# A change to a kernel

A Trainium2 kernel in raw Bass. Each change is traced through the code before it is run; then its result is given, and at the end why.

## The inputs

From the reference program:

~~~python
D_MODEL = 1024
BATCH = 1
SEQ = 256
DEPTH = 2
N_HEADS = 8
N_KV_HEADS = 2
HEAD_DIM = 64
ATTN_WIDTH = N_HEADS * HEAD_DIM
KV_WIDTH = N_KV_HEADS * HEAD_DIM
WINDOW = 128
ROT_DIM = HEAD_DIM // 4
ROPE_THETA = 500000.0
HGRN_HEADS = 4
HGRN_HEAD_DIM = 128
HGRN_WIDTH = HGRN_HEADS * HGRN_HEAD_DIM
CHUNK = 64
NORM_EPS = 1e-6
MASK_VALUE = -1e30
SPLITS = (ATTN_WIDTH, KV_WIDTH, KV_WIDTH, ATTN_WIDTH,
          HGRN_WIDTH, HGRN_WIDTH, HGRN_WIDTH, HGRN_WIDTH,
          D_MODEL, D_MODEL)
IN_WIDTH = 2 * ATTN_WIDTH + 2 * KV_WIDTH + 4 * HGRN_WIDTH + 2 * D_MODEL
N_MIXERS = 2
N_A = (DEPTH + 1) // 2
N_B = DEPTH // 2
A_HEADS = 16
A_QK_DIM = 64
A_V_DIM = 64
A_KV_RANK = 256
IDX_HEADS = 8
IDX_DIM = 64
TOPK_MAX = 256
A_SPLITS = [A_HEADS * A_QK_DIM,
            A_HEADS * A_QK_DIM + A_KV_RANK,
            A_HEADS * A_QK_DIM + A_KV_RANK + IDX_HEADS * IDX_DIM,
            A_HEADS * A_QK_DIM + A_KV_RANK + IDX_HEADS * IDX_DIM + IDX_DIM]
B_HEADS = 8
def setup_inputs(seed=0):
    out = dict(first_inputs(seed))
    for name, value in second_inputs(seed + 1).items():
        if name != "x":
            out[name + "_2"] = value
    return out
def setup_inputs(seed=0):
    import zlib
    import numpy as np
    out = dict(_drawn_inputs(seed))
    spreads = {}
    factors = {'norm_w': 3.656,
     'attn_sinks': 8.0,
     'hgrn_norm_w': 5.477,
     'lb_logits': 8.0,
     'ada_b_2': 3.616,
     'a_kv_norm_2': 8.0,
     'b_subln_2': 8.0}
    for name, (base, spread) in spreads.items():
        noise = np.random.default_rng([zlib.crc32(name.encode()), seed]).standard_normal(out[name].shape)
        drawn = base * np.exp(spread * noise) if base else spread * noise
        out[name] = __import__('jax').numpy.asarray(drawn.astype(out[name].dtype))
    for name, factor in factors.items():
        out[name] = (out[name] * factor).astype(out[name].dtype)
    return out
~~~

## The kernel

This version passes the check below. Parts that the changes do not touch are left out, as marked.

~~~python
from contextlib import ExitStack
import numpy as np
import concourse.bass as bass
from concourse import mybir
ALU = mybir.AluOpType
ACT = mybir.ActivationFunctionType
AX = mybir.AxisListType
F32 = mybir.dt.float32
F32R = mybir.dt.float32r
I32 = mybir.dt.int32
P = 128
T = 256
NT = T // P
D = 1024
KT = D // P
HD = 64
HALF = 512
# ... lines 18 to 24 left out
RING = 4
PARTS = 3
NBUCKET = 32
DIST = 3 * P - 1
# ... lines 29 to 53 left out
def build_program(nc, I, out):
    with ExitStack() as ctx:
# ... lines 56 to 58 left out
        def S(name):
            if name not in sems:
                sems[name] = ctx.enter_context(nc.semaphore(name))
            return sems[name]
        lin_ps = ctx.enter_context(nc.psum_tensor("lin_ps", [P, 4, HALF], F32))
        tmp_ps = ctx.enter_context(nc.psum_tensor("tmp_ps", [P, 4, HALF], F32))
        ring = sb("ring", [P, RING, 4, HALF])
        x = sb("x", [P, NT, D])
        whi = sb("whi", [P, PARTS, 2, HALF], F32R)
        wlo = sb("wlo", [P, PARTS, 2, HALF], F32R)
# ... lines 69 to 133 left out
        onehot, relvec = at(2, DIST)[0:NBUCKET + 1], at(2.5, DIST)[0:16]
# ... lines 135 to 138 left out
        kT = at(2, KT, T)
# ... lines 140 to 153 left out
        units, halves, halves_at = [], [], {}
        visits = []
        count = {}
        def bump(name, n=1):
            count[name] = count.get(name, 0) + n
            return count[name]
# ... lines 160 to 164 left out
            return S(f"lin_read{half}"), n + 1
# ... lines 166 to 171 stand in the diff
        block = ctx.enter_context(nc.Block())
        @block.tensor
        def _(pe):
            pending = [0]
            lin_last, lin_turns = [1], [0, 0]
            def unit(parts, split):
                n = len(units)
                landed = 16 * len(parts) + (units[n - RING]["landed"] if n >= RING else 0)
                units.append({"parts": parts, "landed": landed})
# ... lines 181 to 188 stand in the diff
                pe.wait_ge(S(f"w_landed{n % RING}"), units[n]["landed"])
                return ring[:, n % RING]
            def used(ins):
                n, pending[0] = pending[0], 0
                ins.then_inc(S("w_used"), n)
                value = bump("w_used", n)
                for u in units:
                    if "release" not in u:
                        u["release"] = (S("w_used"), value)
                return S("w_used"), value
            def take_halves(width, *parts):
# ... lines 200 to 206 stand in the diff
                ins.then_inc(S("half_used"), 1)
                value = bump("half_used")
                for name in names:
                    finished(name, (S("half_used"), value))
            def finished(name, event):
                done[name] = event
                halves_at[name] = count.get("half_used", 0), count.get("w_used", 0)
# ... lines 214 to 217 left out
            def operand_ready(first, second):
                pe.wait_ge(*first)
                rest.append(second)
            def operand(k0):
                if k0 and rest:
# ... lines 223 to 229 left out
            def close_tmp(ins, name):
                ins.then_inc(S("tmp_full"), 1)
                finished(name, (S("tmp_full"), bump("tmp_full")))
# ... lines 233 to 241 left out
            def product_tok(ps, src, k, i, hi, lo, first, last):
                xh, xl = (v[:, k, i * P:(i + 1) * P] for v in src)
                pe.matmul(ps, xh, hi, start=first, stop=False, skip_group_check=True)
                pe.matmul(ps, xh, lo, start=False, stop=False, skip_group_check=True)
                return pe.matmul(ps, xl, hi, start=False, stop=last, skip_group_check=True)
            def product_feat(ps, src, k, hi, lo, first, last):
                xh, xl = (v[:, k, :] for v in src)
                pe.matmul(ps, hi, xh, start=first, stop=False, skip_group_check=True)
# ... lines 250 to 252 left out
            def linear_part(name, w, c0, n, src, k0, kts=KT, k_src=0, half=None,
                            mid=None):
                if k0 == 0:
                    opened[name] = open_lin(name, half)
                ps = opened[name]
                operand(k0)
                for r, hi, lo in take_halves(n, (slice(0, n), win(w, c0, n, k0))):
                    for k in range(2):
                        kk = k0 + r + k
# ... lines 262 to 267 left out
            def linear_tok(name, w, c0, n, src, kts=KT, k_src=0):
                for k0 in range(0, kts, 4):
                    linear_part(name, w, c0, n, src, k0, kts, k_src)
            def feat_units(name, ps, w, c0, src):
                for k0 in (0, 4):
                    operand(k0)
                    for r, hi, lo in take_halves(HALF, (slice(0, HALF), win(w, c0, HALF, k0))):
                        for k in range(2):
                            kk = k0 + r + k
                            for c in range(4):
                                cols = slice(c * P, (c + 1) * P)
                                mm = product_feat(ps[:, c // 2, (c % 2) * T:(c % 2) * T + T], src, kk,
                                                  hi[:, k, cols], lo[:, k, cols], kk == 0 and c % 2 == 0,
# ... lines 281 to 377 left out
            close_tmp(pe.transpose(ps[:, 0, P:P + 5 + 8 * KT], stackB[:], ident[0:5 + 8 * KT, 0:5 + 8 * KT]), "cols")
            ps = open_tmp("relvec")
            pe.wait_ge(S("rel_landed"), 32)
            close_tmp(pe.matmul(ps[0:16, 0, 0:DIST], relT[:], onehot[:], start=True, stop=True), "relvec")
            quads_a = [(i, g) for i in range(NT) for g in range(2)]
            for L in range(2):
# ... lines 384 to 391 left out
                linear_feat(f"f{L}qh", w, QH0, hT)
                linear_tok(f"f{L}kv", w, K0, 256, hT)
                ada(2)
                linear_tok(f"f{L}q", w, Q0, HALF, hT)
                parts = [(c, first, k0) for c, first in
                         (("i", I0), ("z", Z0), ("g", G0), ("ga0", GA0), ("ga1", GA0 + HALF)) for k0 in (0, 4)]
                for lv in range(LEVELS + 1):
# ... lines 399 to 412 left out
                    c, first, k0 = parts[lv]
                    linear_part(f"f{L}{c}", w, first, HALF, hT, k0)
                pe.wait_ge(S("f_rope"), L + 1)
                transposes(f"f{L}kT", [kdup[:, i, g].rearrange("p a d -> p (a d)") for g in range(2) for i in range(NT)])
                transposes(f"f{L}qT", [qkv[:, i, k * P:(k + 1) * P] for k in range(4) for i in range(NT)])
                ps = open_lin(f"f{L}ho")
                wait_read(f"f{L}lv{LEVELS - 1}", f"f{L}lv{LEVELS}")
                for h in range(4):
                    cols = slice(h * P, (h + 1) * P)
                    pe.matmul(ps[:, 0, cols], scor[:, 2 * h, :], vh[:, 0, cols], start=True, stop=True)
                    pe.matmul(ps[:, 1, cols], cross[:, h, :], vh[:, 0, cols], start=True, stop=False)
                    mm = pe.matmul(ps[:, 1, cols], scor[:, 2 * h + 1, :], vh[:, 1, cols], start=False, stop=True)
                mm.then_inc(S("hgrn_out"), 1)
                finished(f"f{L}ho", (S("hgrn_out"), bump("hgrn_out")))
                def gates(name, first, k0):
                    return lambda half: linear_part(f"f{L}{name}", w, first, HALF, hT, k0, half=half)
# ... lines 429 to 431 left out
                wait_read(f"f{L}kT", f"f{L}qT")
                attention(f"f{L}a", quads_a,
# ... lines 434 to 439 left out
                          half=turn_lin[f"f{L}ho"][0])
# ... lines 441 to 444 left out
                for c in range(2):
                    linear_tok(f"f{L}uh{c}", I["w_up_hgrn"][L], c * HALF, HALF, hT, kts=4, k_src=4)
# ... lines 447 to 451 left out
                for c in range(2):
                    linear_part(f"f{L}ua{c}", I["w_up_attn"][L], c * HALF, HALF, hT, 0, kts=4,
# ... lines 454 to 462 left out
            def mixed(name):
                pe.wait_ge(S(f"{name}x"), 1)
                feature_major(f"{name}hT", x)
                operand_ready((S("mixed_low"), bump("mixed")), (S("mixed_low"), bump("mixed")))
            def project(name, w):
                feature_major(f"{name}oT", hs)
                operand_ready(read_of(f"{name}oT0"), read_of(f"{name}oT1"))
# ... lines 470 to 475 stand in the diff
                for g in range(groups + 1):
# ... lines 477 to 480 left out
                    if g >= 1:
                        pe.wait_ge(S(f"{name}act"), g)
                        b = (g - 1) % 2
                        for c in range(2):
                            for r, hi, lo in take_halves(HALF, (slice(0, HALF), win(w2, c * HALF, HALF, 4 * (g - 1)))):
# ... lines 486 to 489 left out
                                                         g == groups and r + k == 3)
# ... lines 491 to 496 stand in the diff
            ps = open_lin("s0misc")
            psk = open_tmp("s0ik")
            for k0 in (0, 4):
                operand(k0)
                for r, hi, lo in take_halves(392, (slice(0, T), win(w, 1024, T, k0)),
                                             (slice(T, T + 8), win(w, 1856, 8, k0)),
                                             (slice(264, 328), win(w, 1792, HD, k0)),
                                             (slice(328, 392), win(w, 1792, HD, k0))):
                    for k in range(2):
                        kk = k0 + r + k
# ... lines 507 to 511 left out
                    half_used(mm, "s0misc", "s0ik")
            linear_feat("s0iq", w, 1280, hT)
            wait_read("s0ik", "s0iq")
            for i in range(NT):
                for g in range(2):
                    W = P * (i + 1)
                    ps = open_tmp(f"s0idx{i}{g}")
# ... lines 519 to 523 left out
                    close_tmp(mm, f"s0idx{i}{g}")
                if i == 0:
                    linear_feat("s0q0", w, 0, hT)
            linear_feat("s0q1", w, HALF, hT)
            pe.wait_ge(S("s0ckvn"), 1)
            transposes("s0ckvT", [ckv[:, i, r * P:(r + 1) * P] for r in range(2) for i in range(NT)])
# ... lines 530 to 537 left out
            wait_read("s0ckvT")
# ... lines 539 to 560 left out
            wait_read("s0q0", "s0q1", "s0k0", "s0k1", "s0v0", "s0v1")
            heads = (lambda t: lambda g, j, a: t[a * HD:(a + 1) * HD, 2 * g + j, :])
            attention("s0", quads_16, heads(qT), heads(kT),
# ... lines 564 to 568 left out
            mixed("s2")
            for n in range(2):
                for part in range(2):
                    if n or part:
                        ada(2)
                    linear_feat(f"s2{'qk'[part]}{n}", w, part * D + n * HALF, hT)
            for n in range(2):
                if n == 0:
                    ada(2)
                linear_tok(f"s2v{n}", w, 2 * D + n * HALF, HALF, hT)
            ada_close()
            wait_read(*(f"s2{part}{n}" for part in "qkv" for n in range(2)))
            attention("s2", quads_16, heads(qT), heads(kT),
                      lambda b, head: vv[:, b, head * P:(head + 1) * P], P, 2, D, (Pq_second, pT_second), lag=2)
            wait_read("s2o0", "s2o1")
            project("s2", I["b_w_o_2"][0])
            mlp("s3", I["mlp_w1_2"][1], I["mlp_w2_2"][1], ())
        def full_tmp_of(eng, name):
            eng.wait_ge(*done[name])
            n = turn_tmp[name]
            return tmp_ps[:, 2 * (n % 2):2 * (n % 2) + 2, :]
        def full_lin_of(eng, name):
            eng.wait_ge(*done[name])
            half = turn_lin[name][0]
            return lin_ps[:, 2 * half:2 * half + 2, :]
        def read(ins, name):
            ins.then_inc(read_of(name)[0], 1)
        def flat(v):
            return v.rearrange("p a b -> p (a b)")
        @block.sync
        def _(sp):
            for n, unit in enumerate(units):
                if n >= RING:
                    sp.wait_ge(*units[n - RING]["release"])
                slot = ring[:, n % RING]
                for cols, src in unit["parts"]:
                    if isinstance(src, str):
                        r = cols
                        dst = slot.rearrange("p a b -> p (a b)")[:, r * D:(r + 1) * D].rearrange(
                            "p (h d) -> p h d", h=16)
                        sp.dma_start(dst, I["a_w_uv_2"][0, :, r * P:(r + 1) * P, :].rearrange(
                            "h p d -> p h d")).then_inc(S(f"w_landed{n % RING}"), 16)
                    elif src.shape[1] == KT:
                        sp.dma_start(slot.rearrange("p a b -> p (a b)").rearrange("p (k r) -> p k r", k=KT),
                                     src).then_inc(S(f"w_landed{n % RING}"), 16)
                    else:
                        sp.dma_start(slot[:, :, cols], src).then_inc(S(f"w_landed{n % RING}"), 16)
# ... lines 616 to 619 left out
        def _(pool):
            def step(ins):
                ins.then_inc(S("pool_step"), 1)
                pool.wait_ge(S("pool_step"), bump("pool_step"))
# ... lines 624 to 645 left out
                               ).then_inc(S("levels"), 1)
# ... lines 647 to 660 stand in the diff
                pool.wait_ge(S(f"{name}var"), 1)
# ... lines 662 to 669 left out
            rstd("s0c", row, one, "s0misc")
            rstd("s0ln", mv[:, :, 1], one, "s0y1")
            rstd("s1ln", mv[:, :, 1], one, "s1y1")
            for i in range(NT):
                rstd(f"s2h{i}", st[:, 1, i, :], st[:, 2, i, :], f"s2o{i}")
            rstd("s2ln", mv[:, :, 1], one, "s2y1")
            rstd("s3ln", mv[:, :, 1], one, "s3y1")
            lows(len(halves), count["w_used"])
        @block.scalar
        def _(act):
            def step(ins):
                ins.then_inc(S("act_step"), 1)
                act.wait_ge(S("act_step"), bump("act_step"))
# ... lines 683 to 706 left out
                              ).then_inc(S(f"gbias_landed{j}"), 16)
# ... lines 708 to 714 stand in the diff
                    if n >= PARTS:
                        act.wait_ge(S("half_used"), n - PARTS + 1)
                    act.copy(whi[:, n % PARTS, :, 0:width], ring[:, u % RING, 2 * h:2 * h + 2, 0:width]
                             ).then_inc(S("high_formed"), 1)
                    formed[0] = n + 1
            def ahead(name):
                high_parts(halves_at[name][0] + PARTS, halves_at[name][1])
            def full_tmp(name):
                ahead(name)
                return full_tmp_of(act, name)
            def full_lin(name):
                ahead(name)
                return full_lin_of(act, name)
            def high_of(name, k0, cols=None):
                ps = flat(full_tmp(name))
                if cols is None:
                    ins = act.copy(flat(hThi[:, k0:k0 + 4, :]), ps)
                elif isinstance(cols, list):
                    for k, col in enumerate(cols):
                        ins = act.activation(hThi[:, k0 + k, :], ps[:, k * T:(k + 1) * T], ACT.Copy, scale=col)
                else:
                    ins = act.activation(flat(hThi[:, k0:k0 + 4, :]), ps, ACT.Copy, scale=cols)
                ins.then_inc(S("operand_high"), 1)
            def squares(name, ready, after=None):
                if after:
                    ahead(after)
# ... lines 741 to 744 left out
            def exps(name, n, W, Pq):
                ahead(f"{name}s{n}")
# ... lines 747 to 751 left out
            def attention(name, quads, per, bufs, sink=False, evacuate={}, lag=1):
                Pq, pT = bufs
                for n in range(len(quads) + lag):
# ... lines 755 to 761 left out
                    if n >= lag:
                        m = n - lag
                        ps = full_tmp(f"{name}p{m}")
# ... lines 765 to 772 left out
            act.wait_ge(*read_of("cols"))
# ... lines 774 to 781 left out
            act.wait_ge(*read_of("relvec"))
            act.dma_start(scratch, relvec).then_inc(S("scratch_written"), 16)
            for L in range(2):
# ... lines 785 to 792 left out
                ahead(f"f{L}f")
# ... lines 794 to 803 left out
                ps = full_lin(f"f{L}qh")
                read(act.activation(flat(qin), flat(ps), ACT.Silu), f"f{L}qh")
# ... lines 806 to 863 left out
            def mlp(name, layer):
                mixed(name, layer, 1)
                for g in range(8):
# ... lines 867 to 870 left out
                    ps = full_tmp(f"{name}u{g}")
# ... lines 872 to 878 left out
                ahead(f"{name}y1")
            mixed("s0", 0, 0)
            norm_weights(0)
            ps = full_tmp("s0ik")
            read(act.copy(ikT[:], ps[:, 0, 0:T]), "s0ik")
            ps = full_lin("s0misc")
            act.copy(ckv[:], ps[:, :, 0:T]).then_inc(S("s0ckv"), 1)
            read(act.mul(iw[:], ps[:, :, T:T + 8], 8 ** -0.5 * HD ** -0.5), "s0misc")
# ... lines 887 to 890 left out
            ps = full_lin("s0iq")
            read(act.copy(flat(iqT), flat(ps)), "s0iq")
            for i in range(NT):
                for g in range(2):
                    n = 2 * i + g
                    W = P * (i + 1)
                    ps = full_tmp(f"s0idx{i}{g}")
# ... lines 898 to 902 left out
                    read(ins, f"s0idx{i}{g}")
                if i == 0:
                    ps = full_lin("s0q0")
                    read(act.mul(flat(qT[:, 0:4, :]), flat(ps), HD ** -0.5), "s0q0")
            ps = full_lin("s0q1")
            read(act.mul(flat(qT[:, 4:8, :]), flat(ps), HD ** -0.5), "s0q1")
            for r in range(2):
                ps = full_tmp(f"s0wuk{r}")
                read(act.copy(wukT[:, r, :], flat(ps)), f"s0wuk{r}")
            for i in range(NT):
                ps = full_lin(f"s0v{i}")
                read(act.copy(vv[:, i, :], flat(ps)), f"s0v{i}")
            for h in range(2):
                ps = full_tmp(f"s0k{h}")
                read(act.copy(flat(kT[:, 4 * h:4 * h + 4, :]), flat(ps)), f"s0k{h}")
# ... lines 918 to 921 left out
            ahead("s0y1")
            mlp("s1", 0)
            mixed("s2", 1, 0)
            for n in range(2):
                for part, dst, scale in (("q", qT, HD ** -0.5), ("k", kT, 1.0)):
                    ps = full_lin(f"s2{part}{n}")
                    read(act.mul(flat(dst[:, 4 * n:4 * n + 4, :]), flat(ps), scale), f"s2{part}{n}")
# ... lines 929 to 931 left out
            for n in range(2):
                ps = full_lin(f"s2v{n}")
                read(act.copy(vv[:, :, n * HALF:(n + 1) * HALF], ps), f"s2v{n}")
            def heads_norm(i):
                ps = full_lin(f"s2o{i}")
                act.activation(osq[:, i, :], flat(ps), ACT.Square).then_inc(S("s2osq"), 1)
            attention("s2", quads, 2, (Pq_second, pT_second), evacuate={8: lambda: heads_norm(0)}, lag=2)
# ... lines 939 to 941 left out
            ahead("s2y1")
            mlp("s3", 1)
        @block.vector
        def _(dve):
# ... lines 946 to 956 stand in the diff
                    ins = dve.tensor_tensor(flat(lo[:, k0:k0 + 4, :]), ps, flat(hi[:, k0:k0 + 4, :]), ALU.subtract)
                elif isinstance(cols, list):
                    for k, col in enumerate(cols):
                        ins = dve.scalar_tensor_tensor(lo[:, k0 + k, :], ps[:, k * T:(k + 1) * T], col,
                                                       hi[:, k0 + k, :], ALU.mult, ALU.subtract)
                else:
                    ins = dve.scalar_tensor_tensor(flat(lo[:, k0:k0 + 4, :]), ps, cols, flat(hi[:, k0:k0 + 4, :]),
                                                   ALU.mult, ALU.subtract)
# ... lines 965 to 970 left out
            step(dve.memset(levelge[:, LEVELS, :], 0.0))
# ... lines 972 to 981 stand in the diff
            step(dve.tensor_copy(posf[:], posi[:]))
# ... lines 983 to 991 left out
            for part in TURN_PARTS:
                step(dve.scalar_tensor_tensor(ang[:], angk[:], -part, ang[:], ALU.mult, ALU.add))
# ... lines 994 to 997 left out
            dve.tensor_tensor(lbw[:, 0:2, :], lbw[:, 0:2, :], lbw[:, 2, :].unsqueeze(1).broadcast_to([P, 2, 4]),
                              ALU.subtract).then_inc(S("lb_max"), 1)
# ... lines 1000 to 1005 left out
            step(dve.tensor_tensor(lbw[:, 3, :], lbw[:, 3, :], lbw[:, 0, :], ALU.subtract))
# ... lines 1007 to 1013 left out
            step(dve.tensor_tensor(lams[:, 2:3], lams[:, 1:2], lams[:, 0:1], ALU.subtract))
# ... lines 1015 to 1017 left out
            def ada_close():
                n = folded[0]
                if visited[0] == 0 or f"adaT{n}" not in done:
                    return
                if visited[0] < len(visits) and visits[visited[0]][1] < KT * (n + 1):
# ... lines 1023 to 1029 stand in the diff
                    ins = dve.scalar_tensor_tensor(modc[:, layer, row, :].rearrange("p (h c) -> p h c", h=2),
                                                   ps[:, j:j + 2, :, 0], offset, bias, ALU.add, ALU.add)
# ... lines 1032 to 1045 stand in the diff
                    dve.wait_ge(*read_of(visits[visited[0] - 1][0]))
                    read(dve.tensor_tensor(adaacc[:], ps[:, 0, :], adaacc[:], ALU.add), name)
                visited[0] += 1
# ... lines 1049 to 1055 stand in the diff
                for a in range(2):
# ... lines 1057 to 1062 left out
            def maximum(name, n, g, scores, sink=None):
                step(dve.tensor_reduce(qst[:, n, 0, :], scores, AX.X, ALU.max))
                if sink is not None:
                    step(dve.tensor_tensor(qst[:, n, 0, :], qst[:, n, 0, :], sink, ALU.max))
                    dve.tensor_tensor(qst[:, n, 4, :], sink, qst[:, n, 0, :], ALU.subtract)
# ... lines 1068 to 1073 left out
            for L in range(2):
# ... lines 1075 to 1079 left out
                ada()
# ... lines 1081 to 1087 stand in the diff
                if L == 1:
# ... lines 1089 to 1097 left out
                step(dve.tensor_tensor(flat(gate_p), flat(gate_p if L else gate_min), flat(gate_lnsum), ALU.subtract))
# ... lines 1099 to 1105 left out
                if L == 1:
                    for h in range(4):
# ... lines 1108 to 1113 stand in the diff
                    buf = decay[lv % 2]
                    if lv >= 3:
                        dve.wait_ge(*done[f"f{L}lv{lv - 2}"])
                    if lv < LEVELS:
# ... lines 1118 to 1121 left out
                        if 2 * b <= CHUNK:
                            dve.tensor_tensor(d[:, :, 1, :], g[:, :, 1, :], ref, ALU.subtract)
                        else:
                            dve.tensor_copy(d[:, :, 1, :], g[:, :, 1, :])
                        ins = dve.tensor_tensor(d[:, :, 0, :], ref, g[:, :, 0, :], ALU.subtract)
                    else:
                        g = G.rearrange("p h (c t) -> p h c t", c=4)
                        d = buf.rearrange("p h (c t) -> p h c t", c=4)
                        def end(c):
                            return g[:, :, c, CHUNK - 1:CHUNK].broadcast_to([P, 4, CHUNK])
                        dve.tensor_copy(d[:, :, 2, :], g[:, :, 2, :])
                        dve.tensor_tensor(d[:, :, 3, :], g[:, :, 3, :], end(2), ALU.add)
                        dve.tensor_tensor(d[:, :, 1, :], end(1), g[:, :, 1, :], ALU.subtract)
                        step(dve.tensor_tensor(d[:, :, 0, :], end(0), g[:, :, 0, :], ALU.subtract))
                        ins = dve.tensor_tensor(d[:, :, 0, :], d[:, :, 0, :], end(1), ALU.add)
                    ins.then_inc(S("level_diff"), 1)
                def factors(lv):
# ... lines 1139 to 1141 left out
                    dve.tensor_tensor(d[:, :, 1, :], d[:, :, 1, :], q[:, :, 1, :], ALU.mult)
# ... lines 1143 to 1149 stand in the diff
                        dve.wait_ge(*read_of(f"f{L}lv{lv - 1}"))
                    read(dve.copy_predicated(scor[:], levelmask[:, lv, :].bitcast(I32).unsqueeze(1).broadcast_to([P, 8, P]),
                                             ps.rearrange("p (n t) -> p n t", n=8)), f"f{L}lv{lv}")
                def rotate():
                    dve.wait_ge(*read_of(f"f{L}kv"))
                    dve.wait_ge(*read_of(f"f{L}q"))
                    dve.wait_ge(S("trig"), 1)
                    for i in range(NT):
# ... lines 1158 to 1164 left out
                        dve.tensor_tensor(x1, ropet[:, 0], ropet[:, 1], ALU.subtract)
                        step(dve.tensor_tensor(x2, ropet[:, 2], ropet[:, 3], ALU.add))
                    for i in range(NT):
                        for a in range(2):
# ... lines 1169 to 1174 stand in the diff
                    factors(lv)
                    gather(lv - 1)
                    if lv - 1 in ADA_LEVELS:
# ... lines 1178 to 1184 stand in the diff
                    dve.memset(st[:, 0, :, 4:8], 1.0)
                dve.tensor_reduce(st[:, 0, :, 0:4], hs[:, :, 0:HALF].rearrange("p i (h d) -> p i h d", h=4),
# ... lines 1187 to 1193 stand in the diff
                                            st[:, 2, i, 0:4].unsqueeze(2).broadcast_to([P, 4, P]), ALU.mult)
                read(ins, f"f{L}ho")
                dve.wait_ge(*read_of(f"f{L}ho"))
# ... lines 1197 to 1217 left out
                total(3)
# ... lines 1219 to 1225 stand in the diff
                                            rden[:, i, 0:8].unsqueeze(2).broadcast_to([P, 8, HD]), ALU.mult)
                read(ins, f"{name}o0")
                dve.wait_ge(*read_of(f"{name}o0"))
# ... lines 1229 to 1231 left out
                low_of(f"f{L}aT0", 0)
# ... lines 1233 to 1244 stand in the diff
                    dve.tensor_tensor(hs[:, :, cols], hs[:, :, cols], gh[:, :, cols], ALU.add
                                      ).then_inc(S("f_merged"), 1)
                    low_of(f"f{L}mT{c}", 4 - 4 * c)
# ... lines 1248 to 1254 stand in the diff
            dve.wait_ge(S("lnp_landed"), 32)
# ... lines 1256 to 1259 left out
            def mixed(name):
                for h in range(2):
# ... lines 1262 to 1264 left out
                    dve.tensor_tensor(flat(hTlo[:, 4 * h:4 * h + 4, :]), whole,
                                      flat(hThi[:, 4 * h:4 * h + 4, :].bitcast(F32)), ALU.subtract
                                      ).then_inc(S("mixed_low"), 1)
            def residual(name, n, after):
                if n < 3:
# ... lines 1270 to 1272 left out
                    for m in ((0,), (1, 2))[j]:
                        dve.wait_ge(*read_of(f"adaT{3 * layer + m}"))
                    step(dve.tensor_tensor(fold[:], b, scale, ALU.mult))
                    step(dve.tensor_tensor(shift, shift, fold[:], ALU.add))
                    dve.tensor_tensor(scale, scale, g, ALU.mult).then_inc(S("folded"), 1)
# ... lines 1278 to 1284 stand in the diff
                    step(dve.scalar_tensor_tensor(x[:, :, cols], x[:, :, cols], ALPHA, hs[:, :, cols],
                                                  ALU.mult, ALU.add))
                    for i in range(NT):
                        ins = dve.bn_stats(bns[:, i, c, :], x[:, i, cols])
# ... lines 1289 to 1294 left out
                for i in range(NT):
                    ins = dve.tensor_scalar(x[:, i, :], x[:, i, :], mv[:, i, 0:1], st[:, 2, i, 0:1],
                                            ALU.subtract, ALU.mult)
# ... lines 1298 to 1312 left out
            def mlp(name, n, after, filled):
# ... lines 1314 to 1320 stand in the diff
                    dve.wait_ge(S(f"{name}hbhi"), g + 1)
                    dve.tensor_tensor(flat(hblo[:, g % 2]), h, flat(hbhi[:, g % 2].bitcast(F32)), ALU.subtract
# ... lines 1323 to 1325 left out
                residual(name, n, after)
            def biased(i, g, a):
                return Mbias[:, 4 * g + a:4 * g + 4:2, 0:P * (i + 1)][:, :, ::-1]
            mixed("s0")
            dve.wait_ge(S("s0css"), 1)
            dve.tensor_scalar(st[:, 1, :, 0], st[:, 0, :, 0], 1.0 / T, LN_EPS, ALU.mult, ALU.add
                              ).then_inc(S("s0cvar"), 1)
            dve.wait_ge(S("s0crstd"), 1)
            for i in range(NT):
                ins = dve.tensor_scalar(ckv[:, i, :], ckv[:, i, :], st[:, 2, i, 0:1], None, ALU.mult)
            ins.then_inc(S("s0ckvn"), 1)
            for i in range(NT):
                for g in range(2):
                    n = 2 * i + g
                    W = P * (i + 1)
                    dve.wait_ge(*read_of(f"s0idx{i}{g}"))
                    for s in range(QUAD):
                        head = 4 * g + 2 * (s % 2) + s // 2
                        r, v = Pq_second[n % 2][:, s, 0:W], iw[:, i, head:head + 1]
# ... lines 1345 to 1348 left out
                        if s < QUAD - 1:
# ... lines 1350 to 1356 stand in the diff
            dve.wait_ge(S("band"), 1)
# ... lines 1358 to 1371 left out
            def total_s0(n):
                i, g = quads[n]
                dve.wait_ge(S("s0exp"), n + 1)
                dve.reciprocal(by_slot(rden[:, i, 4 * g:4 * g + 4]), slots(qst[:, n, 2, :])
# ... lines 1376 to 1382 stand in the diff
            for n, (i, g) in enumerate(quads):
# ... lines 1384 to 1395 left out
            residual("s0", 0, "s1")
            mlp("s1", 1, "s2", ADA_FILLED)
            mixed("s2")
            affine(1, "s2")
            for _ in range(4):
                ada()
            ada_close()
            def combine(n):
                i, g = quads[n]
                W = P * (i + 1)
                dve.wait_ge(S("s2exp"), n + 1)
# ... lines 1407 to 1416 left out
            def heads_variance(i):
                dve.wait_ge(S("s2osq"), i + 1)
                step(dve.tensor_reduce(st[:, 0, i, :], osq[:, i, :].rearrange("p (h d) -> p h d", h=8), AX.X, ALU.add))
                dve.tensor_scalar(st[:, 1, i, :], st[:, 0, i, :], 1.0 / P, LN_EPS, ALU.mult, ALU.add
# ... lines 1421 to 1427 stand in the diff
            for n, (i, g) in enumerate(quads):
                scores = softmax("s2", n, quads, biased, Pq_second)
                maximum("s2", n, g, scores)
# ... lines 1431 to 1438 left out
            residual("s2", 2, "s3")
# ... lines 1440 to 1444 left out
def kernel(**inputs):
# ... lines 1446 to 1455 left out
    args["onehot"] = nc.dram_tensor("onehot_table", onehot.shape, F32, kind="ExternalInput").ap()
# ... lines 1457 to 1460 left out
~~~

## The check

Each version is built for the chip and then run in the instruction-level simulator with its race detector on. The run must end, and the outputs must be finite and agree with the reference within bounds. A version can fail by a data race, a semaphore race, a deadlock, NaN or inf, wrong values, a read of memory that it has not written, or a refusal by the build. The simulator fills memory that was never written with NaN and refuses most reads of bytes that still belong to an earlier tile.

## Change 1, to the kernel above

~~~diff
--- before.py
+++ after.py
@@ -166,6 +166,7 @@
         def stuck(u, plain):
             return any(event[1] > plain and event[0] is S("w_used")
                        for event in (v["release"] for v in units[max(0, u - 2 * RING):max(0, u - RING + 1)]))
+        lows_by = ["dve"]
         def win(w, c0, n, k0=0):
             return w[k0 * P:(k0 + 4) * P, c0:c0 + n].rearrange("(k p) n -> p k n", p=P)
         hT = (hThi, hTlo)
@@ -181,8 +182,10 @@
                 if split is None:
                     pending[0] += 1
                 else:
-                    units[n]["release"] = (S("low_formed"), len(halves) + 2)
-                    halves.extend((n, h, split) for h in range(2))
+                    by = lows_by[0]
+                    for h in range(2):
+                        halves.append((n, h, split, by, bump(f"lows_{by}")))
+                    units[n]["release"] = (S(f"low_{by}"), count[f"lows_{by}"])
                 return n
             def take(*parts):
                 n = unit(parts, None)
@@ -200,7 +203,8 @@
                 first = len(halves)
                 unit(parts, width)
                 for h in range(2):
-                    pe.wait_ge(S("low_formed"), first + h + 1)
+                    by, nth = halves[first + h][3:]
+                    pe.wait_ge(S(f"low_{by}"), nth)
                     slot = (first + h) % PARTS
                     yield 2 * h, whi[:, slot], wlo[:, slot]
             def half_used(ins, *names):
@@ -470,6 +474,7 @@
                 for c in range(2):
                     linear_tok(f"{name}y{c}", w, c * HALF, HALF, hT)
             def mlp(name, w1, w2, filled):
+                lows_by[0] = "pool"
                 mixed(name)
                 groups = 8
                 ys = None
@@ -491,6 +496,7 @@
                                 half_used(mm, f"{name}y{c}", f"{name}hb{g - 1}")
                     if g in filled:
                         ada(2)
+                lows_by[0] = "dve"
             quads_16 = [(i, g) for i in range(NT) for g in range(4)]
             w = I["a_w_in_2"][0]
             mixed("s0")
@@ -647,14 +653,16 @@
             formed = [0]
             def lows(end, plain):
                 for n in range(formed[0], min(end, len(halves))):
-                    u, h, width = halves[n]
+                    u, h, width, by, nth = halves[n]
                     if stuck(u, plain):
                         return
+                    formed[0] = n + 1
+                    if by != "pool":
+                        continue
                     pool.wait_ge(S("high_formed"), n + 1)
                     pool.tensor_tensor(wlo[:, n % PARTS, :, 0:width], ring[:, u % RING, 2 * h:2 * h + 2, 0:width],
                                        whi[:, n % PARTS, :, 0:width].bitcast(F32), ALU.subtract
-                                       ).then_inc(S("low_formed"), 1)
-                    formed[0] = n + 1
+                                       ).then_inc(S("low_pool"), 1)
             def rstd(name, v, y, after=None):
                 if after:
                     lows(halves_at[after][0] + PARTS, halves_at[after][1])
@@ -708,7 +716,7 @@
             formed = [0]
             def high_parts(end, plain):
                 for n in range(formed[0], min(end, len(halves))):
-                    u, h, width = halves[n]
+                    u, h, width = halves[n][:3]
                     if stuck(u, plain):
                         return
                     act.wait_ge(S(f"w_landed{u % RING}"), units[u]["landed"])
@@ -946,11 +954,30 @@
             def step(ins):
                 ins.then_inc(S("dve_step"), 1)
                 dve.wait_ge(S("dve_step"), bump("dve_step"))
+            formed = [0]
+            def ahead(name):
+                end, plain = halves_at[name]
+                for n in range(formed[0], min(end + PARTS, len(halves))):
+                    u, h, width, by, nth = halves[n]
+                    if by == "dve":
+                        if stuck(u, plain):
+                            return
+                        dve.wait_ge(S("high_formed"), n + 1)
+                        dve.tensor_tensor(wlo[:, n % PARTS, :, 0:width], ring[:, u % RING, 2 * h:2 * h + 2, 0:width],
+                                          whi[:, n % PARTS, :, 0:width].bitcast(F32), ALU.subtract
+                                          ).then_inc(S("low_dve"), 1)
+                    formed[0] = n + 1
+            def full_tmp(name):
+                ahead(name)
+                return full_tmp_of(dve, name)
+            def full_lin(name):
+                ahead(name)
+                return full_lin_of(dve, name)
             def variance(name, ss, v, n, eps):
                 dve.wait_ge(S(f"{name}ss"), 1)
                 dve.tensor_scalar(v, ss, 1.0 / n, eps, ALU.mult, ALU.add).then_inc(S(f"{name}var"), 1)
             def low_of(name, k0, cols=None):
-                ps = flat(full_tmp_of(dve, name))
+                ps = flat(full_tmp(name))
                 dve.wait_ge(S("operand_high"), bump("operand_low"))
                 hi, lo = hThi[:].bitcast(F32), hTlo
                 if cols is None:
@@ -972,10 +999,10 @@
             dve.tensor_scalar(levelmask[:, 0, :], levelge[:, 0, :], 0.0, None, ALU.is_equal)
             dve.tensor_tensor(levelmask[:, 1:, :], levelge[:, 1:LEVELS, :], levelge[:, 2:, :], ALU.subtract
                               ).then_inc(S("levels_both"), 1)
-            ps = full_tmp_of(dve, "cols")
+            ps = full_tmp("cols")
             dve.tensor_copy(colA[:], ps[:, 0, 0:P])
             read(dve.tensor_copy(colB[:], ps[:, 0, P:P + 5 + 8 * KT]), "cols")
-            ps = full_tmp_of(dve, "relvec")
+            ps = full_tmp("relvec")
             read(dve.tensor_copy(relvec, ps[0:16, 0, 0:DIST]), "relvec")
             dve.wait_ge(S("small_landed"), 16 * 10)
             dve.wait_ge(S("invf"), 1)
@@ -1023,7 +1050,7 @@
                     return
                 folded[0] += 1
                 layer, g = ADA_GROUPS[n]
-                ps = full_tmp_of(dve, f"adaT{n}")[:, 0, :].rearrange("p (c j r) -> p j c r", c=4, j=4)
+                ps = full_tmp(f"adaT{n}")[:, 0, :].rearrange("p (c j r) -> p j c r", c=4, j=4)
                 for row, j, offset in ADA_COLS[g]:
                     m = 4 * (4 * g + j)
                     bias = colA[:, 24 + 48 * layer + m:24 + 48 * layer + m + 8].rearrange("p (h c) -> p h c", h=2)
@@ -1032,14 +1059,14 @@
                 read(ins, f"adaT{n}")
                 if g in ADA_GATE:
                     row = ADA_GATE[g][0]
-                    ps = full_tmp_of(dve, f"adaG{n}")
+                    ps = full_tmp(f"adaG{n}")
                     dve.wait_ge(S(f"gbias_landed{row}"), 16 * (layer + 1))
                     read(dve.scalar_tensor_tensor(gmod[:, row, :], flat(ps), 1.0, gmod[:, row, :], ALU.add, ALU.add),
                          f"adaG{n}")
             def ada():
                 ada_close()
                 name, slab = visits[visited[0]]
-                ps = full_tmp_of(dve, name)
+                ps = full_tmp(name)
                 if slab % KT == 0:
                     read(dve.tensor_copy(adaacc[:], ps[:, 0, :]), name)
                 else:
@@ -1049,7 +1076,7 @@
             def softmax(name, n, quads, mask, Pq):
                 i, g = quads[n]
                 W = P * (i + 1)
-                ps = full_tmp_of(dve, f"{name}s{n}")
+                ps = full_tmp(f"{name}s{n}")
                 if n >= 2:
                     dve.wait_ge(*done[f"{name}p{n - 2}"])
                 buf = Pq[n % 2]
@@ -1081,7 +1108,7 @@
                 for h in range(2):
                     low_of(f"f{L}hT{h}", 4 * h,
                            [colA[:, 8 * L + k:8 * L + k + 1] for k in range(4 * h, 4 * h + 4)])
-                ps = full_lin_of(dve, f"f{L}f")
+                ps = full_lin(f"f{L}f")
                 dve.tensor_scalar(flat(gate_min), flat(ps), 0.0, None, ALU.min)
                 read(dve.tensor_scalar(flat(gate_max), flat(ps), 0.0, None, ALU.max), f"f{L}f")
                 dve.wait_ge(S("f_pn"), L + 1)
@@ -1108,6 +1135,7 @@
                         ins = dve.tensor_scalar(kin[:, h, :], kin[:, h, :], lbw[:, 4, h:h + 1], None, ALU.mult)
                 step(ins)
                 ada()
+                ahead(f"f{L}qh")
                 dve.wait_ge(*read_of(f"f{L}qh"))
                 dve.nop().then_inc(S("level_ready"), 1)
                 def differences(lv):
@@ -1143,7 +1171,7 @@
                     dve.tensor_tensor(d[:, :, 0, :], d[:, :, 0, :], k[:, :, 0, :], ALU.mult
                                       ).then_inc(S("level_ready"), 1)
                 def gather(lv):
-                    ps = flat(full_tmp_of(dve, f"f{L}lv{lv}"))
+                    ps = flat(full_tmp(f"f{L}lv{lv}"))
                     if lv == 0:
                         dve.wait_ge(S("levels"), 1)
                     else:
@@ -1169,6 +1197,8 @@
                             ins = dve.tensor_copy(kdup[:, i, :, a, :], qkv[:, i, K0:V0].rearrange("p (g d) -> p g d", g=2))
                     ins.then_inc(S("f_rope"), 1)
                 differences(1)
+                ahead(f"f{L}kv")
+                ahead(f"f{L}q")
                 for lv in range(1, LEVELS + 1):
                     if lv < LEVELS:
                         differences(lv + 1)
@@ -1178,7 +1208,7 @@
                         ada()
                     if lv == 5:
                         rotate()
-                ps = full_tmp_of(dve, f"f{L}kT")
+                ps = full_tmp(f"f{L}kT")
                 read(dve.tensor_copy(flat(kTd), flat(ps)[:, 0:2 * T]), f"f{L}kT")
                 dve.wait_ge(S("f_hsq"), L + 1)
                 if L == 0:
@@ -1187,7 +1217,7 @@
                                   AX.X, ALU.add).then_inc(S(f"f{L}hss"), 1)
                 variance(f"f{L}h", st[:, 0], st[:, 1], P, EPS)
                 dve.wait_ge(S(f"f{L}hrstd"), 1)
-                ps = full_lin_of(dve, f"f{L}ho")
+                ps = full_lin(f"f{L}ho")
                 for i in range(NT):
                     ins = dve.tensor_tensor(hs[:, i, HALF:D].rearrange("p (h d) -> p h d", h=4),
                                             ps[:, i, :].rearrange("p (h d) -> p h d", h=4),
@@ -1219,7 +1249,7 @@
                 low_of(f"f{L}bT0", 4, colB[:, 3 + L:4 + L])
                 dve.wait_ge(S(f"{name}prob"), 4)
                 dve.wait_ge(*done[f"{name}o1"])
-                ps = full_lin_of(dve, f"{name}o0")
+                ps = full_lin(f"{name}o0")
                 for i in range(NT):
                     ins = dve.tensor_tensor(hs[:, i, 0:HALF].rearrange("p (h d) -> p h d", h=8),
                                             ps[:, i, :].rearrange("p (h d) -> p h d", h=8),
@@ -1233,12 +1263,12 @@
                 dve.wait_ge(*read_of(f"f{L}gh0"))
                 dve.wait_ge(*read_of(f"f{L}gh1"))
                 for c in range(2):
-                    ps = full_lin_of(dve, f"f{L}uh{c}")
+                    ps = full_lin(f"f{L}uh{c}")
                     cols = slice(c * HALF, (c + 1) * HALF)
                     read(dve.tensor_tensor(gh[:, :, cols], ps, gh[:, :, cols], ALU.mult), f"f{L}uh{c}")
                 for c in range(2):
                     cols = slice(c * HALF, (c + 1) * HALF)
-                    ps = full_lin_of(dve, f"f{L}ua{c}")
+                    ps = full_lin(f"f{L}ua{c}")
                     read(dve.tensor_tensor(hs[:, :, cols], ps, ga[:, :, cols], ALU.mult), f"f{L}ua{c}")
                     dve.wait_ge(*read_of(f"f{L}ua{c}"))
                     dve.wait_ge(*read_of(f"f{L}uh{c}"))
@@ -1248,7 +1278,7 @@
                 ada()
                 for c in range(2):
                     cols = slice(c * HALF, (c + 1) * HALF)
-                    ps = full_lin_of(dve, f"f{L}out{c}")
+                    ps = full_lin(f"f{L}out{c}")
                     read(dve.tensor_tensor(x[:, :, cols], x[:, :, cols], ps, ALU.add), f"f{L}out{c}")
             variance("n", st[:, 0, :, 0], st[:, 1, :, 0], D, EPS)
             dve.wait_ge(S("nrstd"), 1)
@@ -1278,7 +1308,7 @@
                 dve.wait_ge(*read_of(f"adaG{3 * (n // 2) + n % 2 + 1}"))
                 for c in range(2):
                     cols = slice(c * HALF, (c + 1) * HALF)
-                    ps = full_lin_of(dve, f"{name}y{c}")
+                    ps = full_lin(f"{name}y{c}")
                     g = gmod[:, n % 2, cols].unsqueeze(1).broadcast_to([P, NT, HALF])
                     read(dve.tensor_tensor(hs[:, :, cols], ps, g, ALU.mult), f"{name}y{c}")
                     dve.wait_ge(*read_of(f"{name}y{c}"))
@@ -1314,7 +1344,7 @@
                 mixed(name)
                 affine(n - 1, name)
                 for g in range(8):
-                    ps = flat(full_tmp_of(dve, f"{name}u{g}"))
+                    ps = flat(full_tmp(f"{name}u{g}"))
                     h = flat(hidden[g % 2])
                     dve.wait_ge(S(f"{name}relu"), g + 1)
                     read(dve.tensor_tensor(h, ps, h, ALU.mult), f"{name}u{g}")
@@ -1350,7 +1380,7 @@
                             step(ins)
                     ins.then_inc(S("s0idx_used"), 1)
                     dve.wait_ge(S("s0idx_used"), n + 1)
-            ps = flat(full_tmp_of(dve, "s0ckvT"))
+            ps = flat(full_tmp("s0ckvT"))
             for r in range(2):
                 ins = dve.tensor_scalar(ckvT[:, r, :], ps[:, r * T:(r + 1) * T], colB[:, r:r + 1], None, ALU.mult)
             read(ins, "s0ckvT")
@@ -1376,7 +1406,7 @@
                                ).then_inc(S("s0prob"), 1)
             def scaled_out(i):
                 dve.wait_ge(S("s0prob"), 4 * i + 4)
-                ps = full_lin_of(dve, f"s0o{i}")
+                ps = full_lin(f"s0o{i}")
                 read(dve.tensor_tensor(hs[:, i, :].rearrange("p (h d) -> p h d", h=16),
                                        flat(ps).rearrange("p (h d) -> p h d", h=16),
                                        rden[:, i, :].unsqueeze(2).broadcast_to([P, 16, HD]), ALU.mult), f"s0o{i}")
@@ -1421,7 +1451,7 @@
                                   ).then_inc(S(f"s2h{i}var"), 1)
             def heads_scaled(i):
                 dve.wait_ge(S(f"s2h{i}rstd"), 1)
-                ps = full_lin_of(dve, f"s2o{i}")
+                ps = full_lin(f"s2o{i}")
                 read(dve.tensor_tensor(hs[:, i, :].rearrange("p (h d) -> p h d", h=8),
                                        flat(ps).rearrange("p (h d) -> p h d", h=8),
                                        st[:, 2, i, :].unsqueeze(2).broadcast_to([P, 8, P]), ALU.mult), f"s2o{i}")
~~~

### Trace

1. Hunks in order.
- 166: list `lows_by` starts as "dve".
- 181: each entry of `halves` gains an engine and a per-engine ordinal; a unit's release becomes `low_dve` or `low_pool`.
- 200: PE waits on that semaphore before using `whi`/`wlo`.
- 470, 491: units made in `mlp` go to Pool, all others to DVE.
- 647: Pool skips DVE halves and increments `low_pool`.
- 708: ACT unpacks three fields.
- 946: DVE gets `formed`, `ahead`, `full_tmp`, `full_lin`, writing `wlo` from `ring` and `whi`, incrementing `low_dve`.
- 972 to 1421: DVE reads of `full_tmp_of`/`full_lin_of` become the new helpers; explicit `ahead` calls are added for `f{L}qh`, `f{L}kv`, `f{L}q`.

2. Are the ordinals right? With H halves so far, a DVE unit appends (n,0,split,"dve",m+1) and (n,1,split,"dve",m+2), and its release is (`low_dve`, m+2). PE waits `nth` = m+1, then m+2. DVE walks `halves` in order and increments once per DVE half. Pool does the same for its own. `halves[first + h][3:]` gives exactly two fields, and `halves[n][:3]` gives three. Each semaphore has one producer engine, so no wait can be met by a foreign increment.

3. Can a low part overwrite a slot still in use? Half n writes `wlo[:, n % 3]`. DVE first waits `high_formed` >= n+1, and ACT forms high n only after `half_used` >= n-2, meaning that half n-3 is used. Half 3 on slot 0 therefore waits, through ACT, for half 0. At a change of engine the same chain holds, because `high_formed` counts all halves. The ring is protected too: SP reuses the slot after the second low of the unit, which itself followed the second high. The write is ordered.

4. Is the new DVE instruction legal? `tensor_tensor` takes two SBUF inputs, `ring` and `whi`, both starting at partition 0, into SBUF `wlo`. The starting quadrants agree, so the Vector hang with differing quadrants does not apply. Same-engine reads of earlier DVE output are not involved: `ring` comes from DMA and `whi` from ACT, behind a semaphore.

5. Pool used to make lows in a stream separate from the arithmetic. DVE now makes them only where `ahead(name)` is called, up to `halves_at[name][0] + PARTS`. The question at each wait is whether DVE sleeps on something that needs a low it has not yet issued.
- Layer f start: `low_of(f"f{L}hT1")` reaches that point plus 3, then `full_lin(f"f{L}f")` calls `ahead` before its wait, which covers every half of f.
- qh: the wait on `read_of(f"f{L}qh")` now follows `ahead(f"f{L}qh")`. That closes it.
- kv, q: `ahead` for both precedes the level loop, and `rotate` waits for their reads only at lv == 5.
- gh0, gh1 are waited for after `low_of(f"f{L}aT0", 0)`; where the gates' last halves stand relative to aT0 is in lines left out, so this stays open.

6. Second block, s0. The last DVE call before it that forms lows is `full_lin(f"f{L}out{c}")` with L=1, c=1. Let H = `halves_at["f1out1"][0]`. The range is `formed[0]` to `min(H + 3, len(halves))`, so at most halves H, H+1, H+2 are formed.
- DVE then runs `variance("n", ...)`, the wait on `nrstd`, the wait on `lnp_landed`, some unchanged unseen lines, then `mixed("s0")`.
- `mixed` shows a loop of three unseen lines and a subtraction incrementing `mixed_low`. Those lines are unchanged, and the helpers `ahead` and `full_tmp` did not exist on DVE before.
- The next printed line after `mixed("s0")` is `dve.wait_ge(S("s0css"), 1)`, with no gap between them.

7. How many halves does s0misc need? PE loops `for k0 in (0, 4)`, each calling `take_halves(392, ...)` once. One call makes one unit and two halves, so there are four: H, H+1, H+2, H+3. `mixed(name)` on PE makes feature-major tiles of `x` and shows no weight unit. All four halves are made with `lows_by[0]` == "dve", since `mlp` comes later.
- Fourth trip: PE waits `low_dve` >= nth of half H+3.
- Pool does not supply it: `if by != "pool": continue`.
- DVE does not supply it: its bound stopped at H+2.

8. Might an unseen call in `mixed` save it? Even an `ahead` on the s0hT tiles would read a `halves_at` of H, as `finished` records it before any s0misc half exists, giving the same bound H+3 exclusive. `affine` is not called for s0. `stuck` can only shorten the range. The count stays one short.

9. Does `s0css` truly depend on that fourth half? ACT runs `ps = full_lin("s0misc")`, which waits `done["s0misc"]`, the `half_used` value incremented by the last matmul of the second unit's second half. Even the earlier `full_tmp("s0ik")` waits for the same event, since `half_used(mm, "s0misc", "s0ik")` finishes both. Only afterwards does ACT copy `ckv`, increment `s0ckv` and, in the left-out lines, form the squares of ckv. The increment itself is unseen, but `ckv` is the tile that the `s0c` statistic normalises, and it is written only there. So DVE waits for ACT, ACT for PE, PE for `low_dve`, which only DVE can raise, in a later `ahead`.

10. Later places, briefly. The next DVE call of `ahead` is at `full_tmp("s0ckvT")`, after the waits on `s0css`, `s0crstd` and every `read_of(s0idx{i}{g})`. The halves of s0iq and s0q0 also lie before that point, since PE runs `linear_feat("s0iq", ...)` before the idx tiles and `linear_feat("s0q0", ...)` between those of i == 0 and those of i == 1. So more lows are missing over the same stretch. Pool's `rstd("s0c", row, one, "s0misc")` reaches past s0misc, but now skips those halves.

11. Weighing: ordinals, slot reuse and operand legality hold. The cycle at s0misc does not depend on timing: four low halves are needed, at most three are issued before the DVE blocks. No race or bad value is seen ahead of it. The forecast is a hang with PE waiting on `low_dve`, ACT on `half_used` and DVE on `s0css`.

Verdict before the run: it deadlocks (chance of passing: 4 in 100).

### Result

The version deadlocked.

~~~text
DeadlockException: Deadlock detected!
simulate(): machine quiescent with 67 timeline(s) still parked — deadlock:
  core 0 I-2649: parked on SemWait { wait: SyncWait { sync_type: semaphore, id: 114, ant_name: Some("low_dve"), wait_mode: sem_ge_imm, wait_value: Some(124), wait_reg: None }, receive_overhead_ns: 29 }
  core 0 I-2666: parked on Device
~~~

## Trying a fix

Steps 6 to 9 found it: PE's parked wait for `low_dve` 124 is half H+3 of `s0misc`, with H = 120, while DVE sleeps at `s0css`. Step 10 names the same slip at `read_of(s0idx{i}{g})`. Each wait needs `ahead` in front of it.

~~~diff
--- before.py
+++ after.py
@@ -1358,4 +1358,5 @@
                 return Mbias[:, 4 * g + a:4 * g + 4:2, 0:P * (i + 1)][:, :, ::-1]
             mixed("s0")
+            ahead("s0misc")
             dve.wait_ge(S("s0css"), 1)
             dve.tensor_scalar(st[:, 1, :, 0], st[:, 0, :, 0], 1.0 / T, LN_EPS, ALU.mult, ALU.add
@@ -1369,4 +1370,5 @@
                     n = 2 * i + g
                     W = P * (i + 1)
+                    ahead(f"s0idx{i}{g}")
                     dve.wait_ge(*read_of(f"s0idx{i}{g}"))
                     for s in range(QUAD):
~~~

`ahead("s0misc")` reaches H+6, the bound at which Pool formerly waited for `s0cvar`. The `s0idx` calls reach H+10, then H+14, and ACT forms those highs at `s0iq` and `s0q0` without later DVE work. Thus `s0iq` and `s0q0` get all their lows, and `full_tmp("s0ckvT")` covers `s0q1`. Slot order and operands are unchanged. The risk is a later wait of the same kind in left-out lines, such as those of `affine` before the `s2` visits. Chance of passing: 83 in 100.

The patched version passed the check.

The pass confirms that the cycle is gone and that no later one hid behind it; the patched version was not run on a chip. The patch cures the fault and keeps DVE as maker of these lows. Each call waits for highs that need only halves PE uses before the awaited tile. That ACT needs no later DVE work there is partly a guess at left-out lines. Neither hunk ran alone.

## Why change 1 failed

The deciding rule comes from the code: a wait must not precede, on the only producer's queue, the increment it depends on.

In the passing kernel Pool formed every low, and `rstd("s0c", row, one, "s0misc")` carried it past this point before it waited on `s0cvar`. DVE could sleep here because no low that `s0misc` needs depended on DVE work after this wait.

The code settles that a chip would hang too; this is not merely a checker's objection.

The trace in hindsight. Steps 6, 7 and 9 decided it. The parked value also settles the doubt in step 6 about a shorter range: PE had got past the wait for the third low.

Step 9 is false in "it is written only there": `ckv` is also written by DVE's `tensor_scalar` after `s0crstd`. The cycle is unaffected, as that write comes later.

Step 9's link from `ckv` to `s0css` rests on left-out lines. The hang stands without it, since DVE would stop at the wait on `read_of("s0idx00")` instead, with no printed `ahead` before it. Step 5's doubt over gh0 and gh1 is settled: execution got beyond both layers' lows. Step 10's idx waits are covered by the second hunk, which was not run apart. The patched version needed no explicit call in the s2 part.

To carry over. When work that feeds another engine moves into an engine's own in-order stream, count at each of that engine's waits how many items it has issued, and compare that with what the awaited event needs, including waits that bypass the new helper.
